# A change to a kernel

A Trainium2 kernel in Tile for eight cores. Each change is traced through the code before it is run; then its result is given, and at the end why.

## The inputs

From the reference program:

~~~python
D_MODEL = 1024
BATCH = 1
SEQ = 2048
DEPTH = 1
D_MIX = D_MODEL
A_HEADS = 4
A_HEAD_DIM = 128
A_WIDTH = A_HEADS * A_HEAD_DIM
CONV_K = 4
CHUNK = 64
B_Q_HEADS = 8
B_KV_HEADS = 2
B_HEAD_DIM = 64
B_GROUP = B_Q_HEADS // B_KV_HEADS
B_WIDTH = B_Q_HEADS * B_HEAD_DIM
B_KV_WIDTH = B_KV_HEADS * B_HEAD_DIM
WINDOW = 128
BLOCK = 128
IN_SIZES = (A_WIDTH, A_WIDTH, A_WIDTH, A_WIDTH, A_HEADS, A_HEADS,
            B_WIDTH, B_KV_WIDTH, B_KV_WIDTH, B_WIDTH)
IN_COLS = sum(IN_SIZES)
DEEPNORM_ALPHA = (2 * DEPTH) ** 0.25
DEEPNORM_BETA = (8 * DEPTH) ** -0.25
LN_EPS = 1e-5
RMS_EPS = 1e-6
L2_EPS = 1e-6
kernel_name = "hybrid_deltanet_swa_sink_alibi_deepnorm"
_drawn_inputs = setup_float32
def setup_float32(seed: int = 0) -> dict:
    key = jax.random.key(0)
    ks = jax.random.split(key, 10)
    x = jax.random.normal(ks[0], (BATCH, SEQ, D_MODEL), jnp.float32)
    col_scale = np.concatenate([
        np.ones(2 * A_WIDTH), np.full(A_WIDTH, DEEPNORM_BETA), np.ones(A_WIDTH + 2 * A_HEADS),
        np.ones(B_WIDTH + B_KV_WIDTH), np.full(B_KV_WIDTH, DEEPNORM_BETA), np.ones(B_WIDTH)]).astype(np.float32)
    w_in = jax.random.normal(ks[1], (DEPTH, D_MODEL, IN_COLS), jnp.float32) * (D_MODEL ** -0.5) * jnp.asarray(col_scale)
    conv_w = jax.random.normal(ks[2], (DEPTH, CONV_K, 3 * A_WIDTH), jnp.float32) * (CONV_K ** -0.5)
    a_log = jnp.log(jax.random.uniform(ks[3], (DEPTH, A_HEADS), jnp.float32, 1.0, 16.0))
    dt = jnp.exp(jax.random.uniform(ks[4], (DEPTH, A_HEADS), jnp.float32, math.log(1e-3), math.log(1e-1)))
    dt_bias = dt + jnp.log(-jnp.expm1(-dt))
    norm_w = 1.0 + 0.02 * jax.random.normal(ks[5], (DEPTH, A_HEAD_DIM), jnp.float32)
    sinks = 0.5 * jax.random.normal(ks[6], (DEPTH, B_Q_HEADS), jnp.float32)
    w_out = jax.random.normal(ks[7], (DEPTH, D_MIX, D_MODEL), jnp.float32) * (D_MIX ** -0.5) * DEEPNORM_BETA
    ln_g = 1.0 + 0.02 * jax.random.normal(ks[8], (DEPTH, D_MODEL), jnp.float32)
    ln_b = 0.02 * jax.random.normal(ks[9], (DEPTH, D_MODEL), jnp.float32)
    return {"x": x, "w_in": w_in, "conv_w": conv_w, "a_log": a_log, "dt_bias": dt_bias,
            "norm_w": norm_w, "sinks": sinks, "w_out": w_out, "ln_g": ln_g, "ln_b": ln_b}
def setup_float32(seed=0):
    import zlib
    import numpy as np
    out = dict(_drawn_inputs(seed))
    spreads = {}
    factors = {'norm_w': 23.83, 'sinks': 36.698, 'ln_g': 8.98, 'ln_b': 8.558}
    for name, (base, spread) in spreads.items():
        noise = np.random.default_rng([zlib.crc32(name.encode()), seed]).standard_normal(out[name].shape)
        drawn = base * np.exp(spread * noise) if base else spread * noise
        out[name] = __import__('jax').numpy.asarray(drawn.astype(out[name].dtype))
    for name, factor in factors.items():
        out[name] = (out[name] * factor).astype(out[name].dtype)
    return out
def setup_inputs():
    return {k: jnp.asarray(v).astype(jnp.bfloat16) for k, v in setup_float32(0).items()}
~~~

## The kernel

This version passes the check below.

~~~python
import contextlib
import numpy as np
import ml_dtypes
import concourse.bass as bass
import concourse.tile as tile
from concourse import mybir
from concourse.libnrt import PhysicalAddress
from concourse.replica_groups import get_dma_mask_from_physical, logical_to_physical_core_id
BF = mybir.dt.bfloat16
F32 = mybir.dt.float32
ACT = mybir.ActivationFunctionType
ALU = mybir.AluOpType
AX = mybir.AxisListType
PS = bass.MemoryType.PSUM
ALPHA = 2.0 ** 0.25
C_Q, C_K, C_V, C_ZA, C_B, C_QB, C_KB, C_VB, C_ZB, C_END = 0, 512, 1024, 1536, 2048, 2056, 2568, 2696, 2824, 3336
def input_shard_spec():
    return {}
def _tables():
    bf = ml_dtypes.bfloat16
    i = np.arange(128)
    lev = np.zeros((128, 5, 32), np.float32)
    s, c = (i % 32)[:, None], np.arange(32)[None, :]
    for n in range(5):
        b = 1 << n
        lev[:, n] = (s // (2 * b) == c // (2 * b)) & ((s // b) % 2 == 0) & ((c // b) % 2 == 1)
    q, k = i[:, None], i[None, :]
    big = -2.0 ** 30
    prev = np.where(k > q, -(q + 128.0 - k), big)
    cur = np.where(k <= q, -(q - k + 0.0), big)
    none = np.full((128, 128), big)
    dist = np.concatenate([np.concatenate([none, cur], 1), np.concatenate([prev, cur], 1)])
    return dict(lev=lev.astype(bf), dist=dist.astype(bf),
                flag=np.concatenate([np.zeros((128, 1)), np.ones((128, 1))]).astype(np.float32))
def kernel(tc, ins, outs):
    nc = tc.nc
    dram = {k: nc.inline_tensor(np.ascontiguousarray(v), name="tbl_" + k) for k, v in _tables().items()}
    x, w_in, conv_w = ins["x"], ins["w_in"], ins["conv_w"]
    out = outs[0]
    pid = nc.partition_id()
    PE, DVE, AC, PL, SP = nc.tensor, nc.vector, nc.scalar, nc.gpsimd, nc.sync
    with contextlib.ExitStack() as st:
        cst = st.enter_context(tc.tile_pool(name="cst", bufs=1))
        wk = st.enter_context(tc.tile_pool(name="wk", bufs=2))
        ps = st.enter_context(tc.tile_pool(name="ps", bufs=2, space=PS))
        pj = st.enter_context(tc.tile_pool(name="pj", bufs=4, space=PS))
        def P(tag, shape, name, dt=F32):
            if tag == "pj":
                return pj.tile(shape, dt, tag=tag, name=name)
            return ps.tile(shape, dt, tag=tag, name=name)
        def C(shape, name, dt=BF):
            return cst.tile(shape, dt, name=name)
        wo = C([128, 8, 1024], "wo")
        big = C([128, 4096], "big")
        AC.preload_act_table_set("natural_log_exp_and_others")
        w_sb = C([128, 8, C_END], "w_sb")
        wv = w_in[0].rearrange("(k p) c -> p k c", p=128)
        def wload(c0, c1):
            SP.dma_start(w_sb[:, :, c0:c1], wv[:, :, c0:c1])
        cw = C([48, 128], "cw")
        AC.dma_start(cw[:], conv_w[0].rearrange("j (t p) -> (j t) p", p=128))
        w_ab = C([128, 8, 8], "w_ab")
        AC.dma_start(w_ab[:], wv[:, :, C_B:C_B + 8])
        wload(C_K, C_K + 256)
        x_nat = C([128, 3, 1024], "x_nat")
        xr = x[0]
        for b in range(2):
            SP.dma_start(x_nat[:, 1 + b, :], xr[bass.ds(pid * 256 + 128 * b, 128), :])
        start = nc.s_assert_within((pid > 0) * (pid * 256 - 128), 0, 1664)
        SP.dma_start(x_nat[:, 0, :], xr[bass.ds(start, 128), :])
        def bcast(src, n, name, eng):
            t = C([128, n], name)
            eng.dma_start(t[:], src.partition_broadcast(128))
            return t
        alog = bcast(ins["a_log"][0], 4, "alog", AC)
        dtb = bcast(ins["dt_bias"][0], 4, "dtb", AC)
        sinks = bcast(ins["sinks"][0], 8, "sinks", AC)
        nw = C([128, 1], "nw")
        AC.dma_start(nw[:], ins["norm_w"][0].rearrange("(p o) -> p o", o=1))
        flag = C([128, 1], "flag", F32)
        SP.dma_start(flag[:], dram["flag"][bass.ds((pid > 0) * 128, 128), :])
        wload(C_K + 256, C_V)
        lev = C([128, 5, 32], "lev")
        SP.dma_start(lev[:], dram["lev"][:])
        for c0 in (C_V, C_V + 256):
            wload(c0, c0 + 256)
        wload(C_KB, C_ZB)
        wload(C_QB, C_KB)
        dist = C([128, 2, 256], "dist")
        SP.dma_start(dist[:, 1], dram["dist"][128:256, :])
        SP.dma_start(dist[:, 0], dram["dist"][bass.ds((pid > 0) * 128, 128), :])
        wload(C_ZB, C_END)
        wload(C_ZA, C_B)
        wload(C_Q, C_Q + 512)
        wov = ins["w_out"][0].rearrange("(t p) d -> p t d", p=128)
        SP.dma_start(wo[:, 4:8], wov[:, 4:8])
        lng = bcast(ins["ln_g"][0], 1024, "lng", SP)
        lnb = bcast(ins["ln_b"][0], 1024, "lnb", SP)
        st.enter_context(tc.manual_schedule(engines={mybir.EngineType.PE, mybir.EngineType.Activation}))
        onesb = C([128, 128], "onesb")
        DVE.memset(onesb[:], 1.0)
        identb = C([128, 128], "identb")
        PL.affine_select(identb[:], onesb[:], [[1, 128]], ALU.is_equal, 0.0, base=0, channel_multiplier=-1)
        utri = C([128, 128], "utri")
        PL.affine_select(utri[:], onesb[:], [[1, 128]], ALU.is_ge, 0.0, base=0, channel_multiplier=-1)
        maskn = C([128, 128], "maskn", F32)
        PL.memset(maskn[:], 0.0)
        PL.affine_select(maskn[:], maskn[:], [[1, 128]], ALU.is_ge, -1e30, base=0, channel_multiplier=-1)
        meanb = C([128, 128], "meanb")
        DVE.memset(meanb[:], 1.0 / 128)
        zerob = C([128, 512], "zerob")
        DVE.memset(zerob[:], 0.0)
        eps = C([128, 3], "eps", F32)
        for j, v in enumerate((1e-6, 1e-5, 5.12e-10)):
            DVE.memset(eps[:, j:j + 1], v)
        Um = C([128, 8, 128], "Um")
        PL.memset(Um[:], 0.0)
        T64 = C([128, 8, 64], "T64")
        PL.memset(T64[:], 0.0)
        Ic = C([128, 32], "Ic")
        for q in range(4):
            qs = slice(32 * q, 32 * q + 32)
            PL.tensor_copy(Ic[qs], identb[qs, qs])
        vbb = C([128, 3, 2, 65], "vbb")
        PL.memset(vbb[:], 1.0)
        swap = C([128, 128], "swap")
        PL.tensor_copy(swap[:, 0:64], identb[:, 64:128])
        PL.tensor_copy(swap[:, 64:128], identb[:, 0:64])
        pwarm = P("pj", [128, 512], "pwarm")
        def warm(n):
            for _ in range(n):
                PE.matmul(pwarm[:], zerob[:, 0:128], zerob[:], start=True, stop=True)
        warm(7)
        pw = P("dn", [128, 48], "pw", BF)
        PE.transpose(pw[:], cw[:], identb[0:48, 0:48])
        cwT = C([128, 48], "cwT")
        DVE.tensor_copy(cwT[:], pw[:])
        diag_kv = wo[:, 0:4].rearrange("p t d -> p (t d)").rearrange("p (t j m) -> p t j m", t=8, j=4)
        diag_q = C([128, 4, 4, 128], "diag_q")
        def diag(t):
            return diag_q[:, t] if t < 4 else diag_kv[:, t - 4]
        cwf = C([128, 48], "cwf", F32)
        DVE.tensor_copy(cwf[:], pw[:])
        for t in (4, 5, 6, 7):
            cv = cwT[:].rearrange("p (j t) -> p t j", j=4)[:, t].unsqueeze(2).to_broadcast([128, 4, 128])
            DVE.tensor_tensor(diag(t), identb[:].unsqueeze(1).to_broadcast([128, 4, 128]), cv, ALU.mult)
        for t in (8, 9, 10, 11, 0, 1, 2, 3):
            for j in range(4):
                PL.tensor_scalar(diag(t)[:, j], identb[:], cwf[:, 12 * j + t:12 * j + t + 1], None, ALU.mult)
        bias = C([128, 2, 2, 2, 2, 256], "bias")
        def build_bias():
            for b in range(2):
                for h in range(8):
                    PL.tensor_scalar(bias[:, b, h // 4, h % 2, (h // 2) % 2], dist[:, b], 2.0 ** (-(h + 1)), None, ALU.mult)
        xT = C([128, 8, 384], "xT")
        for b in (1, 2, 0):
            for hf in range(2):
                pt = P(("dn", "po")[hf], [128, 4, 128], "pxt", BF)
                for k in range(4):
                    if k == 0:
                        warm(2 if b == 1 and hf == 0 else 1)
                    PE.transpose(pt[:, k], x_nat[:, b, 512 * hf + 128 * k:512 * hf + 128 * k + 128], identb[:])
                dst = xT[:, 4 * hf:4 * hf + 4, 128 * b:128 * b + 128]
                if b == 0:
                    if hf:
                        DVE.tensor_scalar(dst, pt[:], flag[:, 0:1], None, ALU.mult)
                    else:
                        AC.activation(dst, pt[:], ACT.Copy, scale=flag[:, 0:1])
                elif hf:
                    DVE.tensor_copy(dst, pt[:])
                else:
                    AC.copy(dst, pt[:])
        nsink = C([128, 8], "nsink", F32)
        nwf = C([128, 1], "nwf", F32)
        qkvT = C([128, 12, 256], "qkvT")
        sq = C([128, 4, 256], "sq")
        pend = []
        def finish(t, acc):
            e = wk.tile([128, 256], F32, name="ez")
            AC.activation(e[:], acc, ACT.Tanh, scale=0.5)
            DVE.scalar_tensor_tensor(qkvT[:, t], e[:], 1.0, acc, ALU.add, ALU.mult)
            if 4 <= t < 8:
                DVE.tensor_tensor(sq[:, t - 4], qkvT[:, t], qkvT[:, t], ALU.mult)
        def conv(t, hT):
            pc = P("pj", [128, 256], "pc")
            for j in range(4):
                PE.matmul(pc[:], diag(t)[:, j], hT[:, j:j + 256], start=j == 0, stop=j == 3)
            finish(t, pc[:])
        def flush():
            while pend:
                conv(*pend.pop(0))
        def proj(t):
            ph = P("pj", [128, 259], "ph")
            for k in range(8):
                PE.matmul(ph[:], w_sb[:, k, 128 * t:128 * t + 128], xT[:, k, 125:384], start=k == 0, stop=k == 7)
            flush()
            hT = wk.tile([128, 260], BF, name="hT")
            (AC.copy if t % 2 else DVE.tensor_copy)(hT[:, 0:259], ph[:])
            pend.append((t, hT))
        kb = C([128, 384], "kb")
        kw = C([128, 384], "kw")
        qb = C([128, 4, 256], "qb")
        gz = C([128, 8, 256], "gz")
        def f_kb():
            pk = P("pj", [128, 384], "pkb")
            for k in range(8):
                PE.matmul(pk[:], w_sb[:, k, C_KB:C_VB], xT[:, k, :], start=k == 0, stop=k == 7)
            flush()
            DVE.tensor_copy(kb[:], pk[:])
        def f_vb():
            pv = P("pj", [128, 3, 128], "pvb")
            for b in range(3):
                for k in range(8):
                    PE.matmul(pv[:, b], xT[:, k, 128 * b:128 * b + 128], w_sb[:, k, C_VB:C_ZB], start=k == 0, stop=k == 7)
            DVE.tensor_scalar(vbb[:, :, :, 0:64], pv[:].rearrange("p b (k d) -> p b k d", k=2), 0.5, None, ALU.mult)
            pk = P("pj", [128, 384], "pkw")
            PE.matmul(pk[:], swap[:], kb[:], start=True, stop=True)
            AC.copy(kw[:], pk[:])
        def f_qb(i):
            pq = P("pj", [128, 256], "pqb")
            for k in range(8):
                PE.matmul(pq[:], w_sb[:, k, C_QB + 128 * i:C_QB + 128 * i + 128], xT[:, k, 128:384], start=k == 0, stop=k == 7)
            AC.activation(qb[:, i], pq[:], ACT.Copy, scale=0.125)
        def f_z(t):
            pz = P("pj", [128, 256], "pzg")
            for k in range(8):
                c0 = C_ZA + 128 * t if t < 4 else C_ZB + 128 * (t - 4)
                PE.matmul(pz[:], w_sb[:, k, c0:c0 + 128], xT[:, k, 128:384], start=k == 0, stop=k == 7)
            flush()
            ez = wk.tile([128, 256], F32, name="ez")
            AC.activation(ez[:], pz[:], ACT.Tanh, scale=0.5)
            DVE.scalar_tensor_tensor(gz[:, t], ez[:], 1.0, pz[:], ALU.add, ALU.mult)
            if t < 4:
                PL.tensor_scalar(gz[:, t], gz[:, t], nwf[:, 0:1], None, ALU.mult)
        yT = C([128, 8, 256], "yT")
        swa = {}
        ytok = C([128, 2, 512], "ytok")
        def f_s(b, kv):
            swa[b, kv] = [wk.tile([128, 4, 256], BF, name="Pn"), wk.tile([128, 4], F32, name="nm"), None]
            Pn, nm, _ = swa[b, kv]
            ss = [P("pj", [128, 2, 256], "s") for _ in range(2)]
            for g in range(2):
                PE.matmul(ss[g][:], identb[:], bias[:, b, kv, g], start=True, stop=False)
            for i2 in range(2):
                for g in range(2):
                    ks = kb if g == kv else kw
                    PE.matmul(ss[g][:, i2], qb[64 * g:64 * g + 64, 2 * kv + i2, 128 * b:128 * b + 128], ks[64 * g:64 * g + 64, 128 * b:128 * b + 256], start=False, stop=i2 == 1)
            for g in range(2):
                j = 2 * g
                mx = wk.tile([128, 2], F32, name="mx")
                DVE.tensor_reduce(mx[:], ss[g][:], AX.X, ALU.max)
                DVE.scalar_tensor_tensor(nm[:, j:j + 2], mx[:], -1.0, nsink[:, 4 * kv + j:4 * kv + j + 2], ALU.mult, ALU.min)
                for i2 in range(2):
                    AC.activation(Pn[:, j + i2], ss[g][:, i2], ACT.Exp, bias=nm[:, j + i2:j + i2 + 1])
        def f_t(b, kv):
            Pn, nm, _ = swa[b, kv]
            pp = P("po" if b == 0 else "pj", [128, 2, 4, 128], "pp", BF)
            for kbk in range(2):
                for j in range(4):
                    PE.transpose(pp[:, kbk, j], Pn[:, j, 128 * kbk:128 * kbk + 128], identb[:])
            PT = wk.tile([128, 2, 4, 128], BF, name="PT")
            AC.copy(PT[:], pp[:])
            swa[b, kv][2] = PT
            DVE.tensor_tensor(nm[:], nm[:], nsink[:, 4 * kv:4 * kv + 4], ALU.subtract)
            AC.activation(nm[:], nm[:], ACT.Exp)
        def f_v(b, kv):
            Pn, nm, PT = swa[b, kv]
            pO = P("po" if b == 0 else "pj", [128, 4, 65], "pO")
            for j in range(4):
                for kbk in range(2):
                    PE.matmul(pO[:, j], PT[:, kbk, j], vbb[:, b + kbk, kv], start=kbk == 0, stop=kbk == 1)
            den = wk.tile([128, 4], F32, name="den")
            DVE.tensor_tensor(den[:], pO[:, :, 64], nm[:], ALU.add)
            DVE.reciprocal(den[:], den[:])
            DVE.tensor_tensor(ytok[:, b, 256 * kv:256 * kv + 256].rearrange("p (i g d) -> p g i d", i=2, g=2), pO[:, :, 0:64].rearrange("p (g i) d -> p g i d", g=2), den[:].rearrange("p (g i) -> p g i", g=2).unsqueeze(3).to_broadcast([128, 2, 2, 64]), ALU.mult)
        def f_y(b):
            py = P("po" if b == 0 else "pj", [128, 4, 128], "pyt", BF)
            for i in range(4):
                PE.transpose(py[:, i], ytok[:, b, 128 * i:128 * i + 128], identb[:])
            DVE.tensor_tensor(yT[:, 4:8, 128 * b:128 * b + 128], py[:], gz[:, 4:8, 128 * b:128 * b + 128], ALU.mult)
        pys = {}
        def f_out(b, n):
            py = P("pj", [128, 512], "pyo")
            for j, t in enumerate((4, 5, 6, 7)):
                PE.matmul(py[:], yT[:, t, 128 * b:128 * b + 128], wo[:, t, 512 * n:512 * n + 512], start=j == 0, stop=False)
            pys[b, n] = py
        def S(b, kv):
            return 1.1, lambda: f_s(b, kv)
        def Z(i):
            return 1.05, lambda: f_z(i)
        def SWA(b, zs):
            zs = list(zs)
            z = lambda n=1: [Z(zs.pop(0)) for _ in range(n) if zs]
            T = lambda kv: [(0.55, lambda: f_t(b, kv))]
            V = lambda kv: [(0.3, lambda: f_v(b, kv))]
            return ([S(b, 0)] + z() + z() + T(0) + [S(b, 1)] + z() + V(0) + z() + T(1) + z() + V(1) + z() + [(0.3, lambda: f_y(b))])
        fills = [(1.5, lambda t=t: proj(t)) for t in (8, 9, 10, 11)]
        fills += [(1.6, f_kb), (1.6, f_vb)] + [(1.05, lambda i=i: f_qb(i)) for i in range(4)]
        fills += SWA(0, (4, 5, 6, 7))
        fills += [(1.5, lambda t=t: proj(t)) for t in (0, 1, 2, 3)]
        fills += SWA(1, (0, 1, 2, 3))
        def F(t=1.0):
            while fills and t > 0:
                c, fn = fills.pop(0)
                fn()
                t -= c
        proj(4)
        pab = P("dn", [128, 2, 8], "pab")
        for c in range(2):
            for k in range(8):
                PE.matmul(pab[:, c], xT[:, k, 128 + 128 * c:256 + 128 * c], w_ab[:, k], start=k == 0, stop=k == 7)
        tt = C([128, 2, 8], "tt", F32)
        DVE.tensor_scalar(tt[:, :, 0:4], pab[:, :, 0:4], -1.0, None, ALU.mult)
        DVE.tensor_tensor(tt[:, :, 4:8], pab[:, :, 4:8], dtb[:].unsqueeze(1).to_broadcast([128, 2, 4]), ALU.add)
        ab = C([128, 2, 8], "ab", F32)
        AC.activation(ab[:], tt[:], ACT.Abs)
        AC.activation(ab[:], ab[:], ACT.Exp, scale=-1.0)
        AC.activation(ab[:], ab[:], ACT.Ln, bias=1.0)
        sp = C([128, 2, 8], "sp", F32)
        DVE.scalar_tensor_tensor(sp[:], tt[:], 0.0, ab[:], ALU.max, ALU.add)
        ea = C([128, 4], "ea", F32)
        AC.activation(ea[:], alog[:], ACT.Exp)
        gg = C([128, 2, 4], "gg", F32)
        DVE.scalar_tensor_tensor(gg[:], sp[:, :, 4:8], -1.0, ea[:].unsqueeze(1).to_broadcast([128, 2, 4]), ALU.mult, ALU.mult)
        g3 = C([128, 2, 8], "g3")
        gr = C([128, 8], "gr", F32)
        ggf = gg[:].rearrange("p c h -> p (c h)")
        DVE.tensor_copy(g3[:, 0], ggf)
        DVE.tensor_tensor(gr[:], ggf, g3[:, 0], ALU.subtract)
        DVE.tensor_copy(g3[:, 1], gr[:])
        proj(5)
        pG = P("dn", [128, 2, 8], "pG")
        for j in range(2):
            PE.matmul(pG[:, 0], utri[:], g3[:, j], start=j == 0, stop=j == 1)
        for j in range(2):
            PE.matmul(pG[:, 1], onesb[:], g3[:, j], start=j == 0, stop=j == 1)
        G = C([128, 2, 8], "G", F32)
        DVE.tensor_copy(G[:], pG[:])
        beta = C([128, 8], "beta", F32)
        AC.activation(beta[:].rearrange("p (c h) -> p c h", c=2), sp[:, :, 0:4], ACT.Exp, scale=-1.0)
        eGl = C([128, 8], "eGl", F32)
        DVE.tensor_tensor(eGl[:], G[:, 1], G[:, 0], ALU.subtract)
        AC.activation(eGl[:], eGl[:], ACT.Exp)
        neG = C([128, 8], "neG", F32)
        AC.activation(neG[:], G[:, 0], ACT.Exp)
        DVE.tensor_scalar(neG[:], neG[:], -1.0, None, ALU.mult)
        gt = C([128, 8], "gt", F32)
        AC.activation(gt[:], G[:, 1], ACT.Exp)
        AC.activation(nsink[:].rearrange("p (k g i) -> p k g i", k=2, g=2), sinks[:].rearrange("p (k i g) -> p k g i", k=2, i=2), ACT.Copy, scale=-1.0)
        AC.activation(nwf[:], nw[:], ACT.Copy, scale=0.5)
        build_bias()
        gI = C([128, 8, 128], "gI")
        for u in range(8):
            PL.tensor_scalar(gI[:, u], identb[:], gt[:, u:u + 1], None, ALU.mult)
        proj(6)
        Gm = big[:, 0:2048].bitcast(F32).rearrange("p (u t) -> p u t", u=8)
        qf = C([128, 8, 128], "qf")
        for hf in range(2):
            pb = P("po", [128, 4, 128], "pb")
            for i in range(4):
                for j in range(2):
                    PE.matmul(pb[:, i], g3[:, j, 4 * hf + i:4 * hf + i + 1].to_broadcast([128, 128]), utri[:], start=j == 0, stop=j == 1)
            us = slice(4 * hf, 4 * hf + 4)
            for i in range(4):
                u = 4 * hf + i
                DVE.scalar_tensor_tensor(Gm[:, u], pb[:, i], G[:, 0, u:u + 1], maskn[:], ALU.subtract, ALU.add)
            AC.activation(qf[:, us], pb[:], ACT.Exp)
        AT = big[:, 2048:3072].rearrange("p (u t) -> p u t", u=8)
        E = big[:, 3072:4096].rearrange("p (u t) -> p u t", u=8)
        proj(7)
        F(0.1)
        for hf in range(2):
            AC.activation(E[:, 4 * hf:4 * hf + 4], Gm[:, 4 * hf:4 * hf + 4], ACT.Exp)
        pss = P("dn", [128, 8], "pss")
        for h in range(4):
            for c in range(2):
                PE.matmul(pss[:, 4 * c + h:4 * c + h + 1], sq[:, h, 128 * c:128 * c + 128], onesb[:, 0:1], start=True, stop=True)
        f = C([128, 8], "f", F32)
        DVE.tensor_scalar(f[:], pss[:], 4e-6, None, ALU.add)
        ss = C([128, 8], "ss", F32)
        DVE.tensor_copy(ss[:], pss[:])
        DVE.reciprocal(f[:], f[:])
        DVE.tensor_tensor(f[:], f[:], beta[:], ALU.mult)
        kds = C([128, 8], "kds", F32)
        DVE.tensor_tensor(kds[:], f[:], eGl[:], ALU.mult)
        for hf in range(2):
            pk = P("po", [128, 4, 128], "pk")
            for h in range(4):
                kk = qkvT[:, 4 + h, 128 * hf:128 * hf + 128]
                PE.matmul(pk[:, h], kk, kk, start=True, stop=True)
            for h in range(4):
                u = 4 * hf + h
                DVE.scalar_tensor_tensor(AT[:, u], pk[:, h], f[:, u:u + 1], E[:, u], ALU.mult, ALU.mult)
        ATd = C([128, 8, 32], "ATd")
        for q in range(4):
            qs = slice(32 * q, 32 * q + 32)
            DVE.tensor_copy(ATd[qs], AT[qs, :, qs])
        L = C([128, 5, 8, 32], "L")
        def mask(n):
            DVE.tensor_tensor(L[:, n], ATd[:], lev[:, n].unsqueeze(1).to_broadcast([128, 8, 32]), ALU.mult)
        mask(0)
        Uc = C([128, 8, 32], "Uc")
        Tc = C([128, 8, 32], "Tc")
        DVE.tensor_tensor(Uc[:], Ic[:].unsqueeze(1).to_broadcast([128, 8, 32]), L[:, 0], ALU.subtract)
        for n in range(1, 5):
            mask(n)
        F(2.9)
        def tiles(fn):
            for u in range(8):
                for q in range(4):
                    fn(u, slice(32 * q, 32 * q + 32))
        pT = P("dn", [128, 8, 32], "pT")
        tiles(lambda u, qs: PE.matmul(pT[qs, u], Uc[qs, u], Ic[qs], start=True, stop=True))
        AC.copy(Tc[:], pT[:])
        kd = C([128, 8, 128], "kd")
        R = C([128, 8, 256], "R")
        def kside(hf):
            pkt = P("po", [128, 4, 128], "pkt", BF)
            us = slice(4 * hf, 4 * hf + 4)
            for h in range(4):
                PE.transpose(pkt[:, h], qkvT[:, 4 + h, 128 * hf:128 * hf + 128], identb[:])
            for h in range(4):
                u = 4 * hf + h
                AC.activation(R[:, u, 128:256], pkt[:, h], ACT.Copy, scale=neG[:, u:u + 1])
            DVE.tensor_tensor(kd[:, us], pkt[:], kds[:, us].unsqueeze(2).to_broadcast([128, 4, 128]), ALU.mult)
        def vside(hf):
            pvt = P("po", [128, 4, 128], "pvt", BF)
            us = slice(4 * hf, 4 * hf + 4)
            for h in range(4):
                PE.transpose(pvt[:, h], qkvT[:, 8 + h, 128 * hf:128 * hf + 128], identb[:])
            DVE.tensor_tensor(R[:, us, 0:128], pvt[:], kn[:, us].unsqueeze(2).to_broadcast([128, 4, 128]), ALU.mult)
        QK = C([128, 8, 128], "QK")
        qdT = C([128, 8, 128], "qdT")
        def qside(hf):
            pq = P("po", [128, 4, 128], "pq")
            us = slice(4 * hf, 4 * hf + 4)
            for h in range(4):
                PE.matmul(pq[:, h], qkvT[:, 4 + h, 128 * hf:128 * hf + 128], qkvT[:, h, 128 * hf:128 * hf + 128], start=True, stop=True)
            for h in range(4):
                u = 4 * hf + h
                DVE.scalar_tensor_tensor(QK[:, u], pq[:, h], f[:, u:u + 1], E[:, u], ALU.mult, ALU.mult)
            DVE.tensor_tensor(qdT[:, us], qkvT[:, 0:4, 128 * hf:128 * hf + 128], qf[:, us], ALU.mult)
        kn = C([128, 8], "kn", F32)
        I32 = mybir.dt.int32
        hs = C([128, 8], "hs", F32)
        yr = C([128, 8], "yr", F32)
        ti = C([128, 8], "ti", F32)
        DVE.tensor_scalar(hs[:], ss[:], 0.25, 1e-6, ALU.mult, ALU.add)
        DVE.tensor_scalar(ti[:].bitcast(I32), hs[:].bitcast(I32), 1, None, ALU.arith_shift_right)
        DVE.tensor_scalar(yr[:].bitcast(I32), ti[:].bitcast(I32), -1, 0x5f3759df, ALU.mult, ALU.add)
        for _ in range(3):
            DVE.tensor_tensor(ti[:], yr[:], yr[:], ALU.mult)
            DVE.tensor_tensor(ti[:], ti[:], hs[:], ALU.mult)
            DVE.tensor_scalar(ti[:], ti[:], -0.5, 1.5, ALU.mult, ALU.add)
            DVE.tensor_tensor(yr[:], yr[:], ti[:], ALU.mult)
        DVE.tensor_tensor(kn[:], yr[:], hs[:], ALU.mult)
        Y = C([128, 8, 32], "Y")
        for n in range(1, 5):
            F(1.1)
            pY = P("dn", [128, 8, 32], "pY")
            tiles(lambda u, qs: PE.matmul(pY[qs, u], L[qs, n, u], Tc[qs, u], start=True, stop=True))
            AC.copy(Y[:], pY[:])
            F(1.1 if n != 2 else 1.2)
            if n == 2:
                kside(0)
                kside(1)
            pZ = P("dn", [128, 8, 32], "pZ")
            pZt = P("dn", [128, 8, 32], "pZt")
            tiles(lambda u, qs: PE.matmul(pZ[qs, u], Uc[qs, u], Y[qs, u], start=True, stop=True))
            tiles(lambda u, qs: PE.matmul(pZt[qs, u], Y[qs, u], Uc[qs, u], start=True, stop=True))
            if n < 4:
                DVE.tensor_tensor(Tc[:], Tc[:], pZ[:], ALU.subtract)
                DVE.tensor_tensor(Uc[:], Uc[:], pZt[:], ALU.subtract)
            else:
                for q in (0, 2):
                    qs = slice(32 * q, 32 * q + 32)
                    DVE.tensor_tensor(T64[qs, :, 0:32], Tc[qs], pZ[qs], ALU.subtract)
                DVE.tensor_tensor(T64[32:64, :, 32:64], Tc[32:64], pZ[32:64], ALU.subtract)
                for q in range(4):
                    qs = slice(32 * q, 32 * q + 32)
                    DVE.tensor_tensor(Um[qs, :, qs], Uc[qs], pZt[qs], ALU.subtract)
            if n == 3:
                vside(0)
            if n == 4:
                vside(1)
        F(1.1)
        pY = P("dn", [128, 8, 32], "pY5")
        for u in range(8):
            for q in (0, 2):
                a, b = slice(32 * q, 32 * q + 32), slice(32 * q + 32, 32 * q + 64)
                PE.matmul(pY[b, u], AT[a, u, b], T64[a, u, 0:32], start=True, stop=True)
        for q in (1, 3):
            qs = slice(32 * q, 32 * q + 32)
            AC.activation(Y[qs], pY[qs], ACT.Copy, scale=-1.0)
        F(1.1)
        pZ = P("dn", [128, 8, 32], "pZ5")
        pZt = P("dn", [128, 8, 32], "pZt5")
        for u in range(8):
            PE.matmul(pZ[32:64, u], Um[32:64, u, 32:64], Y[32:64, u], start=True, stop=True)
        for u in range(8):
            for q in (0, 2):
                a, b = slice(32 * q, 32 * q + 32), slice(32 * q + 32, 32 * q + 64)
                PE.matmul(pZt[a, u], Y[b, u], Um[b, u, b], start=True, stop=True)
        DVE.tensor_copy(T64[32:64, :, 0:32], pZ[32:64])
        for q in (0, 2):
            a = slice(32 * q, 32 * q + 32)
            AC.copy(Um[a, :, 32 * q + 32:32 * q + 64], pZt[a])
        F(1.1)
        Y6 = C([128, 8, 64], "Y6")
        pY = P("dn", [128, 8, 64], "pY6")
        for u in range(8):
            PE.matmul(pY[64:128, u], AT[0:64, u, 64:128], T64[0:64, u], start=True, stop=True)
        AC.activation(Y6[64:128], pY[64:128], ACT.Copy, scale=-1.0)
        F(1.1)
        pZt = P("dn", [128, 8, 64], "pZt6")
        for u in range(8):
            PE.matmul(pZt[0:64, u], Y6[64:128, u], Um[64:128, u, 64:128], start=True, stop=True)
        DVE.tensor_copy(Um[0:64, :, 64:128], pZt[0:64])
        F(1.1)
        SP.dma_start(wo[:, 0:4], wov[:, 0:4])
        uw = C([128, 8, 256], "uw")
        for i in range(4):
            pu = P("dn", [128, 2, 256], "pu")
            for j in range(2):
                PE.matmul(pu[:, j], Um[:, 2 * i + j], R[:, 2 * i + j], start=True, stop=True)
            if i % 2:
                DVE.tensor_copy(uw[:, 2 * i:2 * i + 2], pu[:])
            else:
                AC.copy(uw[:, 2 * i:2 * i + 2], pu[:])
        F()
        B1 = C([128, 4, 128], "B1")
        A1 = C([128, 4, 128], "A1")
        A2T = C([128, 4, 128], "A2T")
        pA = P("dn", [128, 4, 128], "pA")
        for h in range(4):
            PE.matmul(pA[:, h], kd[:, h], uw[:, h, 128:256], start=True, stop=False)
            PE.matmul(pA[:, h], identb[:], gI[:, h], start=False, stop=True)
        AC.copy(A1[:], pA[:])
        pA2 = P("dn", [128, 4, 128], "pA2")
        for h in range(4):
            PE.matmul(pA2[:, h], uw[:, 4 + h, 128:256], kd[:, 4 + h], start=True, stop=False)
            PE.matmul(pA2[:, h], identb[:], gI[:, 4 + h], start=False, stop=True)
        DVE.tensor_copy(A2T[:], pA2[:])
        pB = P("po", [128, 4, 128], "pB")
        for h in range(4):
            PE.matmul(pB[:, h], kd[:, h], uw[:, h, 0:128], start=True, stop=True)
        AC.copy(B1[:], pB[:])
        F()
        mine = C([128, 4, 2, 128], "mine")
        pAs = P("dn", [128, 4, 128], "pAs")
        pBs = P("dn", [128, 4, 128], "pBs")
        for h in range(4):
            PE.matmul(pAs[:, h], A1[:, h], A2T[:, h], start=True, stop=True)
        for h in range(4):
            PE.matmul(pBs[:, h], A2T[:, h], B1[:, h], start=True, stop=False)
            PE.matmul(pBs[:, h], kd[:, 4 + h], uw[:, 4 + h, 0:128], start=False, stop=True)
        AC.copy(mine[:, :, 0], pAs[:])
        DVE.tensor_copy(mine[:, :, 1], pBs[:])
        every = w_sb[:, :, 512:1536]
        with tc.collective(replica_groups=[list(range(8))], shared_outs=[every], sems=1) as cc:
            inc = cc.remote_dma_broadcast_einops(every, mine[:].rearrange("p h e d -> p (h e d)"), remote_sem=cc.sems[0], repeat="R p f -> S p R f")
            cc.wait_inc(cc.sems[0], inc, acquire=[every])
        while len(fills) > 11:
            F(0.1)
        flush()
        qside(0)
        qside(1)
        q2 = C([128, 4, 256], "q2")
        AC.activation(q2[:], qkvT[:, 0:4], ACT.Square, scale=0.128)
        F()
        QpT = C([128, 2, 4, 128], "QpT")
        Q2T = C([128, 4, 128], "Q2T")
        for c in (1, 0):
            pQ = P("dn", [128, 4, 128], "pQ")
            for h in range(4):
                PE.matmul(pQ[:, h], uw[:, 4 * c + h, 128:256], QK[:, 4 * c + h], start=True, stop=True)
            DVE.tensor_tensor(QpT[:, 0] if c == 0 else Q2T[:], pQ[:], qdT[:, 4 * c:4 * c + 4], ALU.add)
        F()
        pQ = P("dn", [128, 4, 128], "pQ3")
        for h in range(4):
            PE.matmul(pQ[:, h], A1[:, h], Q2T[:, h], start=True, stop=True)
        AC.copy(QpT[:, 1], pQ[:])
        po = []
        for c in range(2):
            p = P("po", [128, 4, 128], "poacc")
            PE.matmul(p[:], zerob[:, 0:128], zerob[:], start=True, stop=False)
            for h in range(4):
                PE.matmul(p[:, h], uw[:, 4 * c + h, 0:128], QK[:, 4 * c + h], start=False, stop=False)
                if c:
                    PE.matmul(p[:, h], B1[:, h], Q2T[:, h], start=False, stop=False)
            po.append(p)
        F(2.2)
        S = big[:].rearrange("p (r h d) -> p r h d", r=8, h=4)
        PL.memset(S[:, 0], 0.0)
        ev = every.rearrange("p r (h e d) -> p r h e d", h=4, e=2)
        DVE.tensor_copy(S[:, 1], ev[:, 0, :, 1])
        for r in range(1, 7):
            pa = P("dn", [128, 2, 128], "pSa")
            for h in range(2):
                PE.matmul(pa[:, h], ev[:, r, h, 0], S[:, r, h], start=True, stop=True)
            DVE.tensor_tensor(S[:, r + 1, 0:2], pa[:], ev[:, r, 0:2, 1], ALU.add)
            pb = P("dn", [128, 2, 128], "pSb")
            for h in range(2):
                PE.matmul(pb[:, h], ev[:, r, 2 + h, 0], S[:, r, 2 + h], start=True, stop=False)
                PE.matmul(pb[:, h], identb[:], ev[:, r, 2 + h, 1], start=False, stop=True)
            AC.copy(S[:, r + 1, 2:4], pb[:])
            F(0.5)
        F(99)
        Sin = C([128, 4, 128], "Sin")
        DVE.tensor_copy(Sin[:].rearrange("p h d -> p (h d)").unsqueeze(1), S.rearrange("p r h d -> p r (h d)")[:, bass.ds(pid, 1)])
        f_out(0, 0)
        AC.preload_act_table_set("natural_log_exp_and_others")
        fin = C([128, 2, 1024], "fin")
        pr = {}
        def o_in(b):
            for h in range(4):
                PE.matmul(po[b][:, h], Sin[:, h], QpT[:, b, h], start=False, stop=h == 3)
        def o_sq(b):
            osq = wk.tile([128, 4, 128], BF, name="osq")
            AC.activation(osq[:], po[b][:], ACT.Square)
            og = wk.tile([128, 4, 128], BF, name="og")
            DVE.tensor_tensor(og[:], po[b][:], gz[:, 0:4, 128 * b:128 * b + 128], ALU.mult)
            pr[b] = P("dn", [128, 4, 128], "pr")
            PE.matmul(pr[b][:], meanb[:], q2[:, :, 128 * b:128 * b + 128], start=True, stop=False)
            return osq, og
        def o_rms(b, osq, og):
            PE.matmul(pr[b][:], meanb[:], osq[:], start=False, stop=True)
            lr = wk.tile([128, 4, 128], F32, name="lr")
            AC.activation(lr[:], pr[b][:], ACT.Ln, bias=eps[:, 2:3])
            rs = wk.tile([128, 4, 128], BF, name="rs")
            AC.activation(rs[:], lr[:], ACT.Exp, scale=-0.5)
            DVE.tensor_tensor(yT[:, 0:4, 128 * b:128 * b + 128], og[:], rs[:], ALU.mult)
        rr, ss2 = {}, {}
        def y_mm(b, n):
            for t in range(4):
                PE.matmul(pys[b, n][:], yT[:, t, 128 * b:128 * b + 128], wo[:, t, 512 * n:512 * n + 512], start=False, stop=t == 3)
        def y_sum(b, n):
            ns = slice(512 * n, 512 * n + 512)
            if n == 0:
                rr[b] = wk.tile([128, 1024], F32, name="r")
                ss2[b] = wk.tile([128, 2, 2], F32, name="st2")
            DVE.scalar_tensor_tensor(rr[b][:, ns], x_nat[:, 1 + b, ns], ALPHA, pys[b, n][:], ALU.mult, ALU.add, accum_out=ss2[b][:, 0, n:n + 1])
            junk = wk.tile([128, 512], BF, name="junk")
            AC.activation(junk[:], rr[b][:, ns], ACT.Square, accum_out=ss2[b][:, 1, n:n + 1])
        def y_norm(b):
            mv = wk.tile([128, 2], F32, name="mv")
            DVE.tensor_tensor(mv[:], ss2[b][:, :, 0], ss2[b][:, :, 1], ALU.add)
            nm2 = wk.tile([128, 1], F32, name="nm2")
            DVE.scalar_tensor_tensor(nm2[:], mv[:, 0:1], -1.0 / 1024, mv[:, 0:1], ALU.mult, ALU.mult)
            rstd = wk.tile([128, 1], F32, name="rstd")
            DVE.tensor_scalar(rstd[:], mv[:, 1:2], nm2[:, 0:1], 0.0, ALU.add, ALU.max)
            AC.activation(rstd[:], rstd[:], ACT.Ln, scale=1.0 / 1024, bias=eps[:, 1:2])
            AC.activation(rstd[:], rstd[:], ACT.Exp, scale=-0.5)
            nb = wk.tile([128, 1], F32, name="nb")
            DVE.scalar_tensor_tensor(nb[:], mv[:, 0:1], -1.0 / 1024, rstd[:], ALU.mult, ALU.mult)
            for n in range(2):
                ns = slice(512 * n, 512 * n + 512)
                xn = wk.tile([128, 512], BF, name="xn")
                AC.activation(xn[:], rr[b][:, ns], ACT.Identity, bias=nb[:, 0:1], scale=rstd[:, 0:1])
                DVE.tensor_tensor(xn[:], xn[:], lng[:, ns], ALU.mult)
                DVE.tensor_tensor(fin[:, b, ns], xn[:], lnb[:, ns], ALU.add)
        o_in(0)
        s0 = o_sq(0)
        o_in(1)
        f_out(0, 1)
        o_rms(0, *s0)
        s1 = o_sq(1)
        f_out(1, 0)
        f_out(1, 1)
        y_mm(0, 0)
        y_sum(0, 0)
        y_mm(0, 1)
        y_sum(0, 1)
        o_rms(1, *s1)
        y_mm(1, 0)
        y_mm(1, 1)
        y_norm(0)
        y_sum(1, 0)
        y_sum(1, 1)
        y_norm(1)
        gath = w_sb[:, :, 1288:3336]
        ov = out[0].rearrange("(r b p) d -> b p r d", b=2, p=128)
        with tc.collective(replica_groups=[list(range(8))], shared_outs=[gath], sems=2) as cc:
            for b in range(2):
                bs = slice(1024 * b, 1024 * b + 1024)
                for arm in tc.SwitchCoreId([mybir.EngineType.Pool, mybir.EngineType.SP], n=256):
                    rank = arm.logical % 8
                    cores = [PhysicalAddress.from_phys(logical_to_physical_core_id(arm.logical - rank + r, arm.node_id_4), node_id=arm.node_id_4) for r in range(8)]
                    masks = [get_dma_mask_from_physical(c.phys, cores[0].phys) for c in cores]
                    if rank:
                        cc.remote_dma(gath[:, rank, bs], fin[:, b], remote_sem=cc.sems[b], pid=cores[0].pnc, routing_id=cores[0].rid, dma_engine_mask=masks[rank])
                    else:
                        if b == 0:
                            cc.wait_entry_barrier(synchronizes=[gath])
                        SP.dma_start(ov[b][:, 0], fin[:, b])
                        cc.wait_inc(cc.sems[b], sum(m.bit_count() for m in masks[1:]), acquire=[gath[:, 1:8, bs]])
                        SP.dma_start(ov[b][:, 1:8], gath[:, 1:8, bs])
~~~

## The check

Each version is built for the chip and then run in the instruction-level simulator with its race detector on. The run must end, and the outputs must be finite and agree with the reference within bounds. A version can fail by a data race, a semaphore race, a deadlock, NaN or inf, wrong values, a read of memory that it has not written, or a refusal by the build. The simulator fills memory that was never written with NaN and refuses most reads of bytes that still belong to an earlier tile. Tile gives a tile its slot at its first write; tiles of one tag take their slots in the order in which the code first writes them, while other ready work may be reordered; a deadlock over slots is found when the kernel is built.

## Change 1, to the kernel above

~~~diff
--- before.py
+++ after.py
@@ -85,13 +85,13 @@
         for c0 in (C_V, C_V + 256):
             wload(c0, c0 + 256)
         wload(C_KB, C_ZB)
+        wload(C_Q, C_Q + 512)
         wload(C_QB, C_KB)
         dist = C([128, 2, 256], "dist")
         SP.dma_start(dist[:, 1], dram["dist"][128:256, :])
         SP.dma_start(dist[:, 0], dram["dist"][bass.ds((pid > 0) * 128, 128), :])
         wload(C_ZB, C_END)
         wload(C_ZA, C_B)
-        wload(C_Q, C_Q + 512)
         wov = ins["w_out"][0].rearrange("(t p) d -> p t d", p=128)
         SP.dma_start(wo[:, 4:8], wov[:, 4:8])
         lng = bcast(ins["ln_g"][0], 1024, "lng", SP)
@@ -220,6 +220,7 @@
             pq = P("pj", [128, 256], "pqb")
             for k in range(8):
                 PE.matmul(pq[:], w_sb[:, k, C_QB + 128 * i:C_QB + 128 * i + 128], xT[:, k, 128:384], start=k == 0, stop=k == 7)
+            flush()
             AC.activation(qb[:, i], pq[:], ACT.Copy, scale=0.125)
         def f_z(t):
             pz = P("pj", [128, 256], "pzg")
@@ -295,10 +296,13 @@
             V = lambda kv: [(0.3, lambda: f_v(b, kv))]
             return ([S(b, 0)] + z() + z() + T(0) + [S(b, 1)] + z() + V(0) + z() + T(1) + z() + V(1) + z() + [(0.3, lambda: f_y(b))])
         fills = [(1.5, lambda t=t: proj(t)) for t in (8, 9, 10, 11)]
-        fills += [(1.6, f_kb), (1.6, f_vb)] + [(1.05, lambda i=i: f_qb(i)) for i in range(4)]
+        fills += [(1.6, f_kb), (1.6, f_vb)]
+        fills += [(1.5, lambda t=t: proj(t)) for t in (0, 1, 2, 3)]
+        fills += [(1.05, lambda i=i: f_qb(i)) for i in range(4)]
+        fills += [(0.55, lambda: qside(0)), (0.55, lambda: qside(1))]
         fills += SWA(0, (4, 5, 6, 7))
-        fills += [(1.5, lambda t=t: proj(t)) for t in (0, 1, 2, 3)]
-        fills += SWA(1, (0, 1, 2, 3))
+        fills += [Z(0), Z(1), Z(2)]
+        fills += SWA(1, (3,))
         def F(t=1.0):
             while fills and t > 0:
                 c, fn = fills.pop(0)
@@ -439,7 +443,7 @@
             for h in range(4):
                 u = 4 * hf + h
                 DVE.scalar_tensor_tensor(QK[:, u], pq[:, h], f[:, u:u + 1], E[:, u], ALU.mult, ALU.mult)
-            DVE.tensor_tensor(qdT[:, us], qkvT[:, 0:4, 128 * hf:128 * hf + 128], qf[:, us], ALU.mult)
+            PL.tensor_tensor(qdT[:, us], qkvT[:, 0:4, 128 * hf:128 * hf + 128], qf[:, us], ALU.mult)
         kn = C([128, 8], "kn", F32)
         I32 = mybir.dt.int32
         hs = C([128, 8], "hs", F32)
@@ -456,11 +460,11 @@
         DVE.tensor_tensor(kn[:], yr[:], hs[:], ALU.mult)
         Y = C([128, 8, 32], "Y")
         for n in range(1, 5):
-            F(1.1)
+            F(2.1)
             pY = P("dn", [128, 8, 32], "pY")
             tiles(lambda u, qs: PE.matmul(pY[qs, u], L[qs, n, u], Tc[qs, u], start=True, stop=True))
             AC.copy(Y[:], pY[:])
-            F(1.1 if n != 2 else 1.2)
+            F(2.1 if n != 2 else 1.6)
             if n == 2:
                 kside(0)
                 kside(1)
@@ -483,7 +487,7 @@
                 vside(0)
             if n == 4:
                 vside(1)
-        F(1.1)
+        F(2.1)
         pY = P("dn", [128, 8, 32], "pY5")
         for u in range(8):
             for q in (0, 2):
@@ -492,7 +496,7 @@
         for q in (1, 3):
             qs = slice(32 * q, 32 * q + 32)
             AC.activation(Y[qs], pY[qs], ACT.Copy, scale=-1.0)
-        F(1.1)
+        F(2.1)
         pZ = P("dn", [128, 8, 32], "pZ5")
         pZt = P("dn", [128, 8, 32], "pZt5")
         for u in range(8):
@@ -505,19 +509,21 @@
         for q in (0, 2):
             a = slice(32 * q, 32 * q + 32)
             AC.copy(Um[a, :, 32 * q + 32:32 * q + 64], pZt[a])
-        F(1.1)
+        F(2.1)
         Y6 = C([128, 8, 64], "Y6")
         pY = P("dn", [128, 8, 64], "pY6")
         for u in range(8):
             PE.matmul(pY[64:128, u], AT[0:64, u, 64:128], T64[0:64, u], start=True, stop=True)
         AC.activation(Y6[64:128], pY[64:128], ACT.Copy, scale=-1.0)
-        F(1.1)
+        F(2.1)
         pZt = P("dn", [128, 8, 64], "pZt6")
         for u in range(8):
             PE.matmul(pZt[0:64, u], Y6[64:128, u], Um[64:128, u, 64:128], start=True, stop=True)
         DVE.tensor_copy(Um[0:64, :, 64:128], pZt[0:64])
-        F(1.1)
+        F(2.1)
         SP.dma_start(wo[:, 0:4], wov[:, 0:4])
+        while len(fills) > 12:
+            F(0.1)
         uw = C([128, 8, 256], "uw")
         for i in range(4):
             pu = P("dn", [128, 2, 256], "pu")
@@ -560,14 +566,8 @@
         with tc.collective(replica_groups=[list(range(8))], shared_outs=[every], sems=1) as cc:
             inc = cc.remote_dma_broadcast_einops(every, mine[:].rearrange("p h e d -> p (h e d)"), remote_sem=cc.sems[0], repeat="R p f -> S p R f")
             cc.wait_inc(cc.sems[0], inc, acquire=[every])
-        while len(fills) > 11:
-            F(0.1)
-        flush()
-        qside(0)
-        qside(1)
         q2 = C([128, 4, 256], "q2")
         AC.activation(q2[:], qkvT[:, 0:4], ACT.Square, scale=0.128)
-        F()
         QpT = C([128, 2, 4, 128], "QpT")
         Q2T = C([128, 4, 128], "Q2T")
         for c in (1, 0):
@@ -589,7 +589,13 @@
                 if c:
                     PE.matmul(p[:, h], B1[:, h], Q2T[:, h], start=False, stop=False)
             po.append(p)
-        F(2.2)
+        F(99)
+        for b in range(2):
+            for n in range(2):
+                f_out(b, n)
+        def keep_warm(n=1):
+            for _ in range(n):
+                PE.matmul(pys[1, 1][:], zerob[:, 0:128], zerob[:], start=False, stop=False)
         S = big[:].rearrange("p (r h d) -> p r h d", r=8, h=4)
         PL.memset(S[:, 0], 0.0)
         ev = every.rearrange("p r (h e d) -> p r h e d", h=4, e=2)
@@ -604,11 +610,10 @@
                 PE.matmul(pb[:, h], ev[:, r, 2 + h, 0], S[:, r, 2 + h], start=True, stop=False)
                 PE.matmul(pb[:, h], identb[:], ev[:, r, 2 + h, 1], start=False, stop=True)
             AC.copy(S[:, r + 1, 2:4], pb[:])
-            F(0.5)
-        F(99)
+            keep_warm()
+        keep_warm()
         Sin = C([128, 4, 128], "Sin")
         DVE.tensor_copy(Sin[:].rearrange("p h d -> p (h d)").unsqueeze(1), S.rearrange("p r h d -> p r (h d)")[:, bass.ds(pid, 1)])
-        f_out(0, 0)
         AC.preload_act_table_set("natural_log_exp_and_others")
         fin = C([128, 2, 1024], "fin")
         pr = {}
@@ -624,7 +629,6 @@
             PE.matmul(pr[b][:], meanb[:], q2[:, :, 128 * b:128 * b + 128], start=True, stop=False)
             return osq, og
         def o_rms(b, osq, og):
-            PE.matmul(pr[b][:], meanb[:], osq[:], start=False, stop=True)
             lr = wk.tile([128, 4, 128], F32, name="lr")
             AC.activation(lr[:], pr[b][:], ACT.Ln, bias=eps[:, 2:3])
             rs = wk.tile([128, 4, 128], BF, name="rs")
@@ -662,16 +666,17 @@
         o_in(0)
         s0 = o_sq(0)
         o_in(1)
-        f_out(0, 1)
+        s1 = o_sq(1)
+        PE.matmul(pr[0][:], meanb[:], s0[0][:], start=False, stop=True)
+        keep_warm()
+        PE.matmul(pr[1][:], meanb[:], s1[0][:], start=False, stop=True)
+        keep_warm(3)
         o_rms(0, *s0)
-        s1 = o_sq(1)
-        f_out(1, 0)
-        f_out(1, 1)
+        o_rms(1, *s1)
         y_mm(0, 0)
         y_sum(0, 0)
         y_mm(0, 1)
         y_sum(0, 1)
-        o_rms(1, *s1)
         y_mm(1, 0)
         y_mm(1, 1)
         y_norm(0)
~~~

### Trace

1. The diff in order.
 - `wload(C_Q, ...)` is issued earlier, into `w_sb` columns 0:512.
 - `f_qb` gains `flush()` before its Activation.
 - `fills` is reordered: proj 0..3 before the four `f_qb`, two `qside` entries, SWA(0), Z(0..2), SWA(1, (3,)).
 - `qdT` is computed on `PL`.
 - The `F` budgets grow (mostly 2.1), and `while len(fills) > 12` appears before `uw`.
 - The inline drain, `flush`, both `qside` calls and one `F()` go.
 - After `poacc`, `F(99)`, four `f_out` and `keep_warm` into `pys[1, 1]`; the `F(0.5)` calls and the late `f_out` calls go.
 - The `osq` matmul leaves `o_rms`; the tail is reordered.

2. How far do the fills get? SWA(0) yields S,Z4,Z5,T,S,Z6,V,Z7,T,V,Y, which is 11 entries. SWA(1) yields S,Z3,T,S,V,T,V,Y, which is 8. The total is 4+2+4+4+2+11+3+8 = 38.
 - F(0.1): proj 8. F(2.9): proj 9, 10.
 - n=1: proj 11 and kb; then vb and proj 0.
 - n=2: proj 1, 2; then, with 1.6, proj 3 and qb0.
 - n=3: qb1 and qb2 (2.1 − 1.05 − 1.05 is exactly 0, so it stops); then qb3, qside 0, qside 1.
 - n=4: S(0,0), Z4; then Z5, T(0,0), S(0,1).
 - Before pY5: Z6, V, Z7. Before pZ5: T, V, Y, Z0. Before pY6: Z1, Z2. Before pZt6: S(1,0), Z3.
 - The last F(2.1): T, S(1,1), V, T. V and Y remain, so the while loop does nothing, and the first `F()` takes both. `F(99)` finds an empty list.

3. Does a fill use a name before it exists? The `qside` lambdas look the name up when called, at n=3. `def qside`, `QK` and `qdT` stand before that loop; `f`, `E` and `qf` are written earlier still. The later `S = big[:]...` rebinding of the name `S` follows all list building, since `SWA` calls `S(b, kv)` while the list is made. `nsink`, `nwf` and `bias` are written before proj(6), while S(0,0) comes at n=4. Closed.

4. Are the q channels complete when `qside(0)` reads `qkvT[:, 0:4]`? proj(0) finds `pend` empty because `f_kb` flushed conv(11). proj(1..3) flush 0..2. proj(3) leaves (3, hT); `f_qb(0)` now runs `flush()`, so conv(3) and `finish(3)` are emitted before qside. With `pq` still live, `pc` takes another of four `pj` slots. Activation then runs Tanh(3) before the `qb` copy; both wait only on work already issued, with no cycle. The added line therefore does the job of the deleted `flush()`. `q2` also reads 0:4 later, when all four are written.

5. Do `vside`, `kside` and the diagonal reload keep their order? conv(11) is issued in n=1 and vside(0) comes in n=3. `diag_kv`, the bytes of `wo[:, 0:4]`, serves t=4..11, whose last conv precedes `SP.dma_start(wo[:, 0:4], ...)`. Convs 0..3 use `diag_q`, a separate tile. The moved `C_Q` load is still emitted before its readers, and Tile orders reader after writer.

6. Could the received broadcast overwrite weights still wanted? `every` is columns 512:1536, read only by proj 4..11. q lies in 0:512, z at 1536:2048 and 2824:3336. proj(11) is in n=1, before the collective. No late reader remains. `gath` 1288:3336 comes after every z and after the `ev` reads in emission order.

7. Is `PL.tensor_tensor` legal? `qdT`, `qkvT` and `qf` are all SBUF bf16 tiles with 128 partitions. The Trainium skill's PSUM page bars GpSimd from PSUM only, and no operand is there; `pq` is still read by DVE. Tile places the wait before the DVE add that reads `qdT`.

8. `po` tag, two slots. If f_t(0, ·) or f_y(0) came after the two `poacc` tiles, they would wait for banks held until the end, and in-order PE would stop. By step 2, T, V and Y of b=0 finish before pZ5; even the fallback of 12 would leave f_y(0) to the first `F()`, ahead of `pB`. For b=1 the tags are `pj`. Between, qside, vside and pp tiles each allocate, fill and get evacuated inside one call. Closed.

9. `pj` tag, four slots. `f_out` takes 4 of 4: pys(0,0), (0,1), (1,0), (1,1). Is any `pj` tile first written after that? The fills are empty, and `keep_warm` reuses `pys[1, 1]`. `pwarm` was last used during the xT transposes. The four allocations wait only for earlier readers (pyt, pO and so on), none of which depends on later PE work. `f_out` reads `yT[:, 4:8]` for b=1, which f_y(1) wrote, and `wo[:, 4:8]`, loaded early.

10. Does `keep_warm` disturb values? It multiplies `zerob` by `zerob`, both memset to 0, with start=False, into a 512-column bank whose bits f_out(1,1) set with start=True. The PSUM page of the Trainium skill says a matmul without `first_mm` adds where the bit is set, so 0 is added. No start occurs in that bank afterwards, and no engine reads it until `y_sum(1,1)`. All keep_warm calls precede y_mm(1,1), which carries stop. Values unchanged.

11. `dn` tag in the tail. pr[0] and pr[1] take the two slots once pSa and pSb of r=6 are read. PE order: o_in(0), pr0·q2, o_in(1), pr1·q2, pr0·osq, warm, pr1·osq, warm ×3, y_mm(0,0). Activation: Square 0, Square 1, Ln 0, Exp 0, Ln 1, Exp 1, then the y_sum squares. Each waits backwards only. The osq matmul with stop precedes its Ln in emission order, and the two groups occupy separate banks. `osq`, `og`, `lr` and `rs` have two slots for two values of b.

12. SWA temporaries: `Pn`, `nm` and `PT` have two slots. S(0,1) follows T(0,0); S(1,0) follows V(0,1); S(1,1) follows T(1,0). At most two `nm` are alive. `E` inside `big` is last read by qside at n=3, far ahead of the `S` writes.

13. Weighing: no certain fault and no unordered access appears. The riskiest new accesses are the early `qside` and the full `pj` tag; the first is closed by `flush()` in `f_qb`, the second by `keep_warm` reusing `pys[1, 1]` with the fills empty. The forecast is a pass, with small residual risk from scheduling the reordered work.

Verdict before the run: it passes the check (chance of passing: 88 in 100).

### Result

The version passed the check.

## Why change 1 passed

A near version read memory that it had not written, or went out of bounds:

~~~text
concourse.bass_interp.WorkerFailure: Worker process crashed during simulation: 1 (exit code 1), 2 (exit code 1), 3 (exit code 1), 4 (exit code 1), 5 (exit code 1), 6 (exit code 1), 7 (exit code 1), 8 (exit code 1)
Worker 1 raised RuntimeError: Attempt to read data for sbuf tensor qkvT_306 (id: 40) accessed memory that's partially uninitialized
(The other workers' errors are in this exception's `raised`, and on stderr.)
~~~

From that version to this one:

~~~diff
--- before.py
+++ after.py
@@ -221,4 +221,5 @@
             for k in range(8):
                 PE.matmul(pq[:], w_sb[:, k, C_QB + 128 * i:C_QB + 128 * i + 128], xT[:, k, 128:384], start=k == 0, stop=k == 7)
+            flush()
             AC.activation(qb[:, i], pq[:], ACT.Copy, scale=0.125)
         def f_z(t):
~~~

The place most easily broken is the last q channel. `proj` only queues its convolution in `pend`, and `conv`, through `finish`, is what writes `qkvT[:, t]`. After `proj(3)` the entry (3, hT) is still queued. In the new `fills` order, `proj(3)` is followed by the four `f_qb` and then `qside(0)` and `qside(1)`, which read `qkvT[:, h]` for h = 0..3.

The change also deletes the old `flush()` that stood before the inline `qside` calls. The `flush()` added in `f_qb` replaces it: `f_qb(0)` emits `conv(3)`, so all four q channels are written before `qside(0)` is reached in the n=3 trip.

The near version differs by that line alone. There nothing between `proj(3)` and `qside(0)` flushes; the next `flush()` is in `f_z(4)`, after both `qside` entries. Its message says the read of `qkvT_306` touched memory that is "partially uninitialized". That fits `qkvT[:, 3]` unwritten beside written channels. The message names the tensor, not the reader; the likely reader is `qside(0)`, in the `PL` product over `qkvT[:, 0:4]`.

The deciding rule comes from the code and the check: Tile orders a reader after an earlier-emitted writer, and the simulator refuses most reads of unwritten bytes, here the near version's read of `qkvT`.

On a chip. No chip run of this version is shown, and a pass in the simulator leaves that open.

The trace in hindsight. Step 4 decided it: it found (3, hT) left in `pend`, the new `flush()` in `f_qb(0)` emitting `conv(3)` before `qside(0)`, and that line replacing the deleted `flush()`. The near version's message confirms the dependence.

The recount of step 2 holds: 38 fills, `qb3` with both `qside` in the second `F` of n=3, and two entries left for the first `F()`. Steps 8 and 9 also recount: 12 remaining would be `f_y(0)` plus 11, and four `f_out` take four `pj` slots. The pass settles the residual doubt about slot deadlock and reordering in this build.

To carry over. When readers of a deferred writer's output are moved earlier in a work list and a `flush()` is deleted, find the last queued entry and check that some call between its producer and the first reader still drains it.
